# A change to a kernel

A Trainium2 kernel in raw Bass. Each change is traced through the code before it is run; then its result is given, and at the end why.

## The inputs

From the reference program:

~~~python
D_MODEL = 2048
BATCH = 1
SEQ = 256
DEPTH = 1
RET_HEADS = 4
RET_QK_DIM = 64
RET_V_DIM = 128
RET_WIDTH = RET_HEADS * RET_V_DIM
RET_CHUNK = 128
RET_COLS = 2 * RET_HEADS * RET_QK_DIM + 2 * RET_WIDTH
RWKV_HEADS = 8
RWKV_HEAD_DIM = 64
RWKV_WIDTH = RWKV_HEADS * RWKV_HEAD_DIM
RWKV_DECAY_RANK = 96
RWKV_A_RANK = 96
RWKV_GATE_RANK = 256
RWKV_GN_EPS = 64e-5
RWKV_COLS = 3 * RWKV_WIDTH + RWKV_DECAY_RANK + RWKV_A_RANK + RWKV_GATE_RANK
MOBA_HEADS = 8
MOBA_HEAD_DIM = 128
MOBA_WIDTH = MOBA_HEADS * MOBA_HEAD_DIM
MOBA_BLOCK = 256
MOBA_TOPK = 3
MOBA_Q_CHUNK = 32
MOBA_COLS = 3 * MOBA_WIDTH
NEG_INF = -1e30
MIX_WIDTH = RET_WIDTH + RWKV_WIDTH + MOBA_WIDTH
IN_COLS = RET_COLS + RWKV_COLS + MOBA_COLS
D_FF = 5632
CONV_WIDTH = 3
NORM_EPS = 1e-6
D_MIX = D_MODEL
D_FOURIER = D_MIX // 2
N_FOURIER_GROUPS = 4
FOURIER_GROUP = D_FOURIER // N_FOURIER_GROUPS
D_MLSTM = D_MIX - D_FOURIER
N_MLSTM_HEADS = 4
HEAD_V = D_MLSTM // N_MLSTM_HEADS
HEAD_QK = HEAD_V // 2
def setup_inputs(seed=0):
    out = dict(first_inputs(seed))
    for name, value in second_inputs(seed + 1).items():
        if name != "x":
            out[name + "_2"] = value
    return out
def setup_inputs(seed=0):
    import zlib
    import numpy as np
    out = dict(_drawn_inputs(seed))
    spreads = {}
    factors = {'rwkv_w_up': 8.0,
     'rwkv_a0': 8.0,
     'rwkv_k_k': 8.0,
     'rwkv_k_a': 8.0,
     'rwkv_ln_w': 8.0,
     'rwkv_ln_b': 8.0,
     'ffn_conv_b': 8.0,
     'norm_mix': 3.687,
     'norm_ffn': 3.528,
     'norm1_w_2': 8.0,
     'mlstm_norm_w_2': 28.191,
     'norm2_w_2': 8.0,
     'b_conv_2': 8.0,
     'norm_f_w_2': 7.708}
    for name, (base, spread) in spreads.items():
        noise = np.random.default_rng([zlib.crc32(name.encode()), seed]).standard_normal(out[name].shape)
        drawn = base * np.exp(spread * noise) if base else spread * noise
        out[name] = __import__('jax').numpy.asarray(drawn.astype(out[name].dtype))
    for name, factor in factors.items():
        out[name] = (out[name] * factor).astype(out[name].dtype)
    return out
~~~

## The kernel

This version passes the check below. Parts that the changes do not touch are left out, as marked.

~~~python
from contextlib import ExitStack, contextmanager
import numpy as np
import concourse.bass as bass
from concourse import mybir
F32 = mybir.dt.float32
F32R = mybir.dt.float32r
ALU = mybir.AluOpType
ACT = mybir.ActivationFunctionType
AX_X = mybir.AxisListType.X
P = 128
S = 256
D = 2048
KT = D // P
DFF = 5632
NFF = DFF // 512
SLAB = 1024
RING = 4
GS = KT // 2
# ... lines 19 to 26 left out
DOWN_HALF = NFF * 4
B2 = B1_DOWN + 2 * DOWN_HALF
# ... lines 29 to 40 left out
NCOLS = _at
# ... lines 42 to 49 left out
N_KEPT = TABS["id64"][0] + TABS["id64"][1]
# ... lines 51 to 64 left out
    at = {}
# ... lines 66 to 77 left out
    at = {}
    for u, spot in zip(range(*units), spots):
# ... lines 80 to 94 left out
        at, n = TABS[name]
# ... lines 96 to 125 left out
        self.n, self.i, self.per, self.last = {}, None, {}, None
    def up(self, sem):
        self.n[sem] = self.n.get(sem, 0) + 1
        v = self.n[sem]
        self.last = (sem, v if self.i is None else v + self.per.get(sem, 0) * self.i)
        return sem, 1
    @contextmanager
    def loop(self, eng, count, per):
        before = dict(self.n)
# ... lines 135 to 137 left out
        for sem in set(self.n) | set(per):
# ... lines 139 to 141 left out
        self.i, self.per, self.last = None, {}, None
# ... lines 143 to 149 left out
        self.step = new("step")
# ... lines 151 to 175 left out
        self.dft_out = new("dft_out")
# ... lines 177 to 205 left out
        self.kept = new("kept")
# ... lines 207 to 219 left out
        self.m_out = new("m_out")
        self.m_ready = new("m_ready")
        self.masked = new("masked")
        self.mix_hi = new("mix_hi")
        self.mix_split = new("mix_split")
# ... lines 225 to 285 left out
        self.y_gated = new("y_gated")
# ... lines 287 to 290 left out
def build(nc, wstream, adastream, x_in, cols_in, conv_in, tabs_in, rw_in, wg_in, out):
    ctx = ExitStack()
    with ctx:
        sem = Semaphores(nc, ctx)
# ... lines 295 to 306 left out
        raw, _ = sb("raw", [P, RING, SLAB])
        whi, _ = sb("whi", [P, RING, SLAB], F32R)
        wlo, _ = sb("wlo", [P, RING, SLAB], F32R)
        hi_h, _ = sb("hi_h", [P, KT * S + 128], F32R)
        lo_h, _ = sb("lo_h", [P, KT * S + 128], F32R)
        hhi, mhi = (hi_h[:, a:a + KT * S].rearrange("p (k s) -> p k s", s=S) for a in (0, 32))
        hlo, mlo = (lo_h[:, a:a + KT * S].rearrange("p (k s) -> p k s", s=S) for a in (0, 32))
        gshi, gs_at = sb("gshi", [P, 2, 4, S], F32R)
        gslo, _ = sb("gslo", [P, 2, 4, S], F32R)
        ada_raw, _ = sb("ada_raw", [P, 2, 2048])
        acc, _ = sb("acc", [P, 2, 2, 256])
        cols, _ = sb("cols", [P, NCOLS])
        conv, _ = sb("conv", [P, 2, NFF, 32])
        modc, _ = sb("modc", [P, 192])
        cact, _ = sb("cact", [P, 32])
        tabs, _ = sb("tabs", [P, N_KEPT])
        colA, _ = sb("colA", [P, 16])
        mu1, _ = sb("mu1", [P, 20])
        cw, _ = sb("cw", [P, 32])
        small, _ = sb("small", [P, 256])
        rstd, _ = sb("rstd", [P, S])
        stat, _ = sb("stat", [P, 8])
        gain2, _ = sb("gain2", [P, 16])
        pc, _ = sb("pc", [P, 16])
        xT, _ = sb("xT", [P, KT, S])
        arena, _ = sb("arena", [P, 15, 1024])
        gT = arena[:, 0:11, :].rearrange("p a (b s) -> p (a b) s", s=S)
        gsf, _ = sb("gs_pages", [P, 4, 1024], F32, offset=gs_at)
# ... lines 335 to 342 left out
        def page(i):
            if i < 15:
                return arena[:, i, :]
            if i < 19:
                return xT[:, 4 * (i - 15):4 * (i - 14), :].rearrange("p a s -> p (a s)")
            return gsf[:, i - 19, :]
        def tiles(i):
            return page(i).rearrange("p (a s) -> p a s", s=S)
# ... lines 351 to 384 left out
        MOBA = [(7, 8, 9, 14), (10, 1, 5, 2)]
# ... lines 386 to 388 left out
        def pe_mix1(pe, st, mm, part, spot):
            def group(g, k0=0, k1=GS, kks=(0, 1)):
# ... lines 391 to 393 left out
                if k1 == GS and kks[-1] == 1:
                    st["free"][pair_of(g)] = (sem.rw_mixed, 4) if g < 4 else (sem.kept, g - 3)
            halves_done = [0]
# ... lines 397 to 401 left out
            for e, g in enumerate(LEAVING[:3]):
                st["free"][pair_of(g)] = (sem.rw_mixed, e + 1)
# ... lines 404 to 460 left out
            for t in range(4):
                def scores_of(src, banks, signal):
                    for h in range(2):
                        for kind, right in enumerate((4, 0)):
                            for b in range(2):
                                tok = slice(b * P, (b + 1) * P)
                                ins = mm(banks[h][:, kind * S + b * P:kind * S + (b + 1) * P],
                                   tiles(src)[rows(h), t, tok], tiles(right)[rows(h), t, tok], True, True)
# ... lines 469 to 480 left out
                for m in range(4):
                    b, h = divmod(m, 2)
# ... lines 483 to 493 left out
                for l in range(1, 6):
# ... lines 495 to 510 left out
                    if l == 2:
                        spot()
# ... lines 513 to 530 left out
                for cc in range(2):
                    o = bank[(6, 4)[cc]]
                    r = rows(cc)
                    for h in range(2):
                        for b in range(2):
                            m = 2 * b + h
                            ch = slice(t * P + h * 64, t * P + h * 64 + 64)
                            bt, kh, vt = (halves(pg)[r, b, ch] for pg in (9, 10, 7))
# ... lines 539 to 543 left out
                spot()
            for c in range(1, 4):
# ... lines 546 to 550 left out
                for h in range(2):
                    for t in range(4):
                        m = mstate[rows(h), (c - 1) % 2, t, :]
                        ins = mm(bank[4 + h][rows(h), t * 64:t * 64 + 64], m,
                           tiles(0)[rows(h), t, c * 64:c * 64 + 64], True, True)
# ... lines 556 to 567 left out
            spot()
# ... lines 569 to 574 left out
            pe.wait_ge(sem.kept, 3)
            for h in range(4):
# ... lines 577 to 583 left out
                mm(o[:, 0:S], tiles(18)[r, 2 + tq, 0:P], tiles(18)[r, tq, :], True)
                mm(o[:, S:S + P], tiles(18)[r, 2 + tq, P:S], tiles(18)[r, tq, P:S], True, True).then_inc(sem.ret_scores, 1)
# ... lines 586 to 594 left out
            spot()
# ... lines 596 to 601 left out
            def moba_scores(n):
                q, k, _, _ = MOBA[n]
                for h in range(4):
                    o = bank[(6, 4, 5, 6)[h]]
                    if h == 0:
                        pe.wait_ge(sem.kept, 5 + 3 * n)
# ... lines 608 to 612 left out
                    mm(o[:, 0:P], tiles(q)[:, h, 0:P], tiles(k)[:, h, 0:P], True)
                    mm(o[:, P:P + S], tiles(q)[:, h, P:S], tiles(k)[:, h, :], True, True).then_inc(sem.mo_scores, 1)
# ... lines 615 to 623 left out
            def moba_values(n):
                v = halves(MOBA[n][2])
                pe.wait_ge(sem.mo_pt, 4 * n + 4)
                pe.wait_ge(sem.kept, 6 + 3 * n)
# ... lines 628 to 635 left out
            spot()
# ... lines 637 to 641 left out
            spot()
            fill(8)
            spot()
# ... lines 645 to 649 left out
            spot()
            moba_values(1)
            spot()
        def act_mix1(act, copy, fn, his):
            def kept(g, dst, f=ACT.Copy, scale=1.0):
                act.wait_ge(sem.slab_used, (g + 1) * GS)
                nc.scalar.activation(page(dst), flat(g % 2), f, scale=scale).then_inc(sem.kept, 1)
            act.wait_ge(sem.mu1_ready, 1)
            for e, g in enumerate(LEAVING):
                his(0, LEFT_AT[e] + 3)
                act.wait_ge(sem.slab_used, LEFT_AT[e])
                for j in range(4):
                    c = 4 * g + j
                    ins = fn(tiles(g)[:, j, :], pair(pair_of(g))[:, j, :], ACT.Identity, scale=mu1[:, c:c + 1])
# ... lines 664 to 666 left out
            fn(tiles(3)[:, 0, :], tiles(3)[:, 0, :], ACT.Tanh).then_inc(sem.lora_act, 1)
            fn(halves(3)[:, 1, :], halves(3)[:, 1, :], ACT.Sigmoid).then_inc(sem.lora_act, 1)
            act.wait_ge(sem.lora_pe, 1)
            for j in range(4):
                ins = fn(tiles(4)[:, j, :], pair(2)[:, j, :], ACT.Sigmoid, bias=col("w0", j))
                if j == 3:
                    ins.then_inc(sem.lora_out, 1)
            his(G_TQK * GS + 3, G_TQK * GS + 7)
            act.wait_ge(sem.lora_pe, 2)
            for j in range(4):
                ins = fn(tiles(5)[:, j, :], pair(2)[:, j, :], ACT.Sigmoid, bias=col("a0", j))
                if j == 3:
                    ins.then_inc(sem.lora_out, 1)
            his(G_TQK * GS + 7, G_TQK * GS + 8)
# ... lines 681 to 685 left out
            his(G_TQK * GS + 8, G_TQK * GS + 9)
            act.wait_ge(sem.lora_pe, 3)
            copy(page(6), flat(2)).then_inc(sem.lora_out, 1)
            act.wait_ge(sem.kk0, 1)
            fn(page(11), page(10), ACT.Square).then_inc(sem.kk_sq, 1)
            his(G_TQK * GS + 9, G_TQK * GS + 10)
            act.wait_ge(sem.kk_ms, 1)
            fn(page(11), page(11), ACT.Sqrt).then_inc(sem.kk_sd, 1)
            his(G_TQK * GS + 10, G_TQK * GS + 11)
            kept(G_TQK, 18)
            for n in range(8):
# ... lines 697 to 701 left out
                copy(halves(7 + n // 2)[:, n % 2, :], bank[(6, 4, 5)[n % 3]]).then_inc(sem.turned_out, 1)
            ahead = [G_TV * GS + 3]
            def upto(f):
                his(ahead[0], G_TV * GS + f + 3)
                ahead[0] = G_TV * GS + f + 3
            for t in range(4):
                f = 8 * t
                upto(f + 2)
                if t in (1, 2):
                    kept(*((G_TV, 21), (G_TG, 22, ACT.Silu))[t - 1])
                for l in range(1, 6):
                    act.wait_ge(sem.u_done, 5 * t + l)
                    copy(UM, bank[4].rearrange("p (m t) -> p m t", t=P)).then_inc(sem.u_out, 1)
                    upto(f + 2 + l)
                act.wait_ge(sem.tx, t + 1)
                copy(WZ, bank[4].rearrange("p (m t) -> p m t", t=P), scale=-1.0).then_inc(sem.wz, 1)
                upto(f + 8)
                act.wait_ge(sem.qy, t + 1)
                copy(tiles(15)[:, t, :], bank[5][:, S:2 * S]).then_inc(sem.y_out, 1)
                act.wait_ge(sem.fh, t + 1)
                for cc in range(2):
                    ins = copy(HM[:, t, cc::2, :], bank[(6, 4)[cc]][:, P:2 * P].rearrange("p (b v) -> p b v", v=64))
                    if cc:
                        ins.then_inc(sem.h_out, 1)
            kept(G_MQ0, 7, scale=P ** -0.5)
            kept(G_MK0, 8)
            upto(32 + 5)
            act.wait_ge(sem.yc, 1)
            fn(page(4), page(15), ACT.Square).then_inc(sem.yc_sq, 1)
            upto(32 + 6)
            act.wait_ge(sem.gn_ms, 1)
            fn(page(4), page(4), ACT.Sqrt).then_inc(sem.gn_sd, 1)
            upto(32 + 8)
            act.wait_ge(sem.ret_values, 1)
            copy(page(13), flat(2))
            nc.scalar.activation(page(0), flat(2), ACT.Square).then_inc(sem.ret_sq, 1)
            kept(G_MV0, 9)
            upto(32 + 9)
# ... lines 740 to 751 left out
            def moba_turned(n, h):
                act.wait_ge(sem.mo_turned, 4 * n + h + 1)
                copy(scores[:, h, :], bank[(6, 4, 5, 6)[h]][:, 0:384]).then_inc(sem.mo_pt, 1)
            def moba_out(n):
                act.wait_ge(sem.mo_values, n + 1)
                copy(page(MOBA[n][3]), flat(2)).then_inc(sem.mo_out, 1)
            def mixed_hi(k):
                act.wait_ge(*((sem.ret_out, 1), (sem.rw_out, 1), (sem.mo_out, 1), (sem.mo_out, 2))[k])
                copy(mhi[:, 4 * k:4 * k + 4, :], tiles(MIXED1[k])).then_inc(sem.mix_hi, 1)
            upto(32 + 11)
            moba_exp(0)
            upto(32 + 13)
            for h in range(4):
                moba_turned(0, h)
            upto(32 + 14)
            moba_out(0)
            upto(32 + 16)
            kept(G_MQ1, 10, scale=P ** -0.5)
            upto(32 + 24)
            kept(G_MK1, 1)
            upto(32 + 28)
            moba_exp(1)
            upto(32 + 30)
            for h in range(4):
                moba_turned(1, h)
            upto(32 + 32)
            kept(G_MV1, 5)
            for k in range(3):
                mixed_hi(k)
            moba_out(1)
            mixed_hi(3)
        def dve_mix1(dve, at, st, tt, ts, stt, unit_rows):
# ... lines 784 to 786 left out
            for e, g in enumerate(LEAVING):
                if e == 3:
                    unit_rows()
                dve.wait_ge(sem.rw_self, e + 1)
                for j in range(4):
                    c = 4 * g + j
                    t = tiles(g)[:, j, :]
                    stt(t[:, 1:S], pair(pair_of(g))[:, j, 0:S - 1], col("mu", c), t[:, 1:S], ALU.mult, ALU.add).then_inc(*at.up(sem.rw_mixed if j == 3 else sem.step))
            unit_rows()
            V.memset(page(12), 1.0).then_inc(*at.up(sem.step))
            one = at.last
            for j in range(4):
                ts(tiles(10)[:, j, :], tiles(1)[:, j, :], col("k_k", j), None, ALU.mult).then_inc(*at.up(sem.kk0 if j == 3 else sem.step))
# ... lines 800 to 806 left out
            tt(page(4), page(7), page(4), ALU.subtract).then_inc(*at.up(sem.clx))
            unit_rows()
            dve.wait_ge(sem.lora_out, 2)
            for j in range(4):
                ts(tiles(12)[:, j, :], tiles(5)[:, j, :], col("k_a", j), mu1[:, 16 + j:17 + j], ALU.mult, ALU.add).then_inc(*at.up(sem.step))
# ... lines 812 to 816 left out
            for j in range(4):
                ts(tiles(13)[:, j, :], tiles(13)[:, j, :], col("r_k", j), None, ALU.mult).then_inc(*at.up(sem.rk_ready if j == 3 else sem.step))
# ... lines 819 to 821 left out
            V.tensor_copy(pc[:].rearrange("p (t c) -> p t c", c=4),
                               tiles(8).rearrange("p t (c s) -> p t c s", s=64)[:, :, :, 63]).then_inc(*at.up(sem.cl_used))
# ... lines 824 to 844 left out
            for t in range(4):
                unit_rows()
# ... lines 847 to 860 left out
                tt(TT, eye, MT, ALU.subtract).then_inc(*at.up(sem.step))
                dve.wait_ge(sem.mt_turned, t + 1)
                tt(TM, eye, bank[6].rearrange("p (m t) -> p m t", t=P), ALU.subtract).then_inc(*at.up(sem.t_ready))
                dve.wait_ge(*at.last)
                tt(MT, L1T, level(1), ALU.mult).then_inc(*at.up(sem.mt))
                for l in range(1, 6):
# ... lines 867 to 869 left out
                    if l == 3:
                        unit_rows()
                    dve.wait_ge(sem.d_done, 5 * t + l)
                    if l < 5:
                        tt(TM, TM, bank[5].rearrange("p (m t) -> p m t", t=P), ALU.subtract).then_inc(*at.up(sem.step))
                    tt(TT, TT, bank[6].rearrange("p (m t) -> p m t", t=P), ALU.subtract).then_inc(*at.up(sem.t_ready))
                dve.wait_ge(sem.y_out, t + 1)
                tt(tiles(0)[:, t, :], tiles(0)[:, t, :], bank[5][:, 0:S], ALU.add).then_inc(*at.up(sem.qy_add))
# ... lines 878 to 886 left out
            for c in range(1, 4):
                dve.wait_ge(sem.chain, c)
                for h in range(2):
                    r, ps = rows(h), bank[4 + h][rows(h), :].rearrange("p (k t v) -> p k t v", k=2, v=64)
                    y = tiles(15)[r, :, c * 64:c * 64 + 64]
# ... lines 892 to 899 left out
                if c == 1:
                    unit_rows()
# ... lines 902 to 905 left out
            unit_rows()
# ... lines 907 to 914 left out
            unit_rows()
# ... lines 916 to 942 left out
            for j in range(4):
                y = tiles(15)[:, j, :]
                ts(y, y, col("ln_w", j), col("ln_b", j), ALU.mult, ALU.add).then_inc(*at.up(sem.step))
            moba_norm(0)
            unit_rows()
# ... lines 948 to 956 left out
            dve.wait_ge(sem.kept, 3)
            tt(page(13), page(13), page(22), ALU.mult).then_inc(*at.up(sem.ret_out))
            unit_rows()
            unit_rows()
# ... lines 961 to 963 left out
            for k, pg in enumerate(MIXED1):
                dve.wait_ge(sem.mix_hi, k + 1)
                tt(mlo[:, 4 * k:4 * k + 4, :], tiles(pg), mhi[:, 4 * k:4 * k + 4, :].bitcast(F32),
                   ALU.subtract).then_inc(*at.up(sem.mix_split))
                if k == 0:
                    unit_rows()
        MQ, MK, MV, MU, MG, MY, MF = 0, 1, (2, 3), (4, 5), (6, 7), (8, 9), (10, 11)
        ORDER2 = ("q", "k", "v0", "u0", "v1", "u1", "g0", "g1")
        KEPT2 = {"q": MQ, "k": MK, "v0": MV[0], "v1": MV[1], "u0": MU[0], "u1": MU[1], "g0": MG[0], "g1": MG[1]}
        MIXED2 = (MF[0], MF[1], MY[0], MY[1])
        def kept2(name):
            return 9 + ORDER2.index(name) + 1
# ... lines 976 to 981 left out
        row_c, row_m, row_b, row_s = (tiles(14)[:, k, :] for k in range(4))
# ... lines 983 to 988 left out
        floor_ = page(22)[:, 512:1024]
        hsq, hrms = page(13)[:, 0:512], page(13)[:, 512:768]
        mask_f, mask_b = page(20)[:, S:2 * S], page(20)[:, 0:S]
        def pe_mix2(pe, st, mm, part, spot):
            def slot(g, s):
                part(B2 + g * GS, g % 2, 2 * s, 2 * s + 2, "tok" if ORDER2[g][0] in "vu" else None,
                     (sem.h_ready, 16, 1) if g == 0 else None)
                if s == 3:
                    st["free"][g % 2] = (sem.kept, 10 + g)
# ... lines 998 to 1003 stand in the diff
                    pe.wait_ge(sem.rows_out, 3)
                    pe.wait_ge(sem.x_ready, 12)
                else:
                    pe.wait_ge(sem.m_out, h)
                for jb in range(2):
                    mm(bank[4][:, jb * S:(jb + 1) * S], tiles(MK)[:, h, jb * P:(jb + 1) * P], tiles(MQ)[:, h, :],
                       jb == 0)
                for bk, row in ((5, row_m), (6, row_s)):
                    for d in range(2):
                        r = 32 * d + h
                        ins = mm(bank[bk][:, d * S:(d + 1) * S], ident[BOTH, r:r + 1].broadcast_to([64, P]), row[BOTH, :],
                           d == 0, True)
                        if bk == 6 and d:
                            ins.then_inc(sem.head_made, 1)
            def head_den(h):
                pe.wait_ge(sem.p_made, h + 1)
                for n, (pp, jb, q, d) in enumerate(PARTS):
                    ins = mm(bank[5][:, d * S + q.start:d * S + q.stop], ones, pp, n == 0, True)
                    if n == 3:
                        ins.then_inc(sem.den_made, 1)
            def head_values(h):
                pe.wait_ge(sem.c_made, h + 1)
                pe.wait_ge(sem.kept, kept2("v0" if h < 2 else "v1"))
                v = halves(MV[h // 2])
                for t in range(2):
                    ch = slice((h % 2) * S + t * P, (h % 2) * S + (t + 1) * P)
                    mm(bank[4][:, t * S:(t + 1) * S], v[:, 0, ch], pf0, t == 0, False)
                    ins = mm(bank[4][:, t * S:(t + 1) * S], v[:, 1, ch], pb1, False, True)
                    if t:
                        ins.then_inc(sem.hval, 1)
            def head_rms(h):
                pe.wait_ge(sem.hsq, h + 1)
                for t in range(2):
                    ins = mm(bank[5][:, 0:S], ones, hsq[:, t * S:(t + 1) * S], t == 0, t == 1)
                    if t:
                        ins.then_inc(sem.hsum, 1)
            def fourier_tokens(n):
                pe.wait_ge(sem.kept, kept2(("u0", "u1")[n // 2]))
                if n:
                    pe.wait_ge(sem.dft_out, 3 * n)
                else:
                    pe.wait_ge(sem.m_out, 3)
                for dt in range(2):
                    for tb in range(2):
                        c = (n % 2) * S + dt * P
                        ins = mm(bank[(4, 5)[dt]], halves(MU[n // 2])[:, tb, c:c + P], dft[:, tb, :], tb == 0, tb == 1)
                        if tb:
                            ins.then_inc(sem.dft_done, 1)
            def fourier_channels(n):
                pe.wait_ge(sem.dft_out, 3 * n + 2)
                a = halves(12)
                for o in range(2):
                    for dt in range(2):
                        for cs in range(2):
                            ins = mm(bank[6][:, o * S:(o + 1) * S], dft[:, dt, cs * S + o * P:cs * S + (o + 1) * P],
                               a[:, dt, cs * S:(cs + 1) * S], o == 0 and dt == 0 and cs == 0, dt == 1 and cs == 1)
                            if o and dt and cs:
                                ins.then_inc(sem.dft_done, 1)
            for s in range(4):
                slot(0, s)
# ... lines 1064 to 1074 left out
            slot(1, 0)
            slot(1, 1)
# ... lines 1077 to 1082 left out
                        ins.then_inc(sem.rows_made, 1)
            slot(1, 2)
            slot(1, 3)
            slot(2, 0)
            pe.wait_ge(sem.rows_out, 1)
            for tb in range(2):
                ins = mm(bank[5][:, tb * 64:(tb + 1) * 64], row_c[BOTH, tb * P:(tb + 1) * P], ident[BOTH, 0:64],
                   tb == 0, True)
                if tb:
# ... lines 1092 to 1124 stand in the diff
                act.wait_ge(sem.slab_used, B2 + (g + 1) * GS)
                f, scale = (ACT.Sigmoid, 1.0) if name[0] == "g" else (ACT.Copy, P ** -0.5 if name == "q" else 1.0)
                nc.scalar.activation(page(KEPT2[name]), flat(g % 2), f, scale=scale).then_inc(sem.kept, 1)
            def ahead(g, s, n=2):
                n0 = B2 + g * GS + 2 * s + 3
                his(n0, n0 + n)
            def head(h, s):
                if s == 0:
                    act.wait_ge(sem.head_made, h + 1)
                    fn(floor_, bank[6], ACT.Exp).then_inc(sem.floor_made, 1)
                    act.wait_ge(sem.masked, h + 1)
                    for n, (pp, jb, q, d) in enumerate(PARTS):
                        ins = fn(pp, pp, ACT.Exp, bias=ccol[:, jb, 4 * d + h:4 * d + h + 1])
                        if n == 3:
                            ins.then_inc(sem.p_exp, 1)
                if s == 2:
                    act.wait_ge(sem.hval, h + 1)
                    fn(hsq, bank[4], ACT.Square).then_inc(sem.hsq, 1)
                if s == 3:
                    act.wait_ge(sem.hms, h + 1)
                    fn(hrms, hrms, ACT.Sqrt).then_inc(sem.hsd, 1)
            def fourier_a(n):
                for dt in range(2):
                    act.wait_ge(sem.dft_done, 3 * n + dt + 1)
                    a = halves(12)[:, dt, :]
                    copy(a[:, 0:S], bank[4 + dt][:, 0:S])
                    copy(a[:, S:2 * S], bank[4 + dt][:, S:2 * S], scale=-1.0).then_inc(sem.dft_out, 1)
            def fourier_y(n):
                act.wait_ge(sem.dft_done, 3 * n + 3)
                copy(halves(MF[n // 2])[:, n % 2, :], bank[6]).then_inc(sem.dft_out, 1)
            act.wait_ge(sem.tables2_landed, 48)
            copy(wg_hi, small[:]).then_inc(sem.wg_hi, 1)
            for s in range(4):
                ahead(0, s)
            kept("q")
            ahead(1, 0)
            act.wait_ge(sem.f_abs, 1)
            fn(f_abs, f_abs, ACT.Exp).then_inc(sem.f_exp, 1)
            act.wait_ge(sem.f_exp, 1)
            fn(f_abs, f_abs, ACT.Ln, bias=1.0).then_inc(sem.f_ln, 1)
            for s in range(1, 4):
                ahead(1, s)
            kept("k")
# ... lines 1168 to 1202 stand in the diff
            tt(wg_lo, small[:], wg_hi.bitcast(F32), ALU.subtract).then_inc(*at.up(sem.wg_ready))
            V.memset(page(22)[:, 0:256], 0.0).then_inc(*at.up(sem.step))
            V.memset(page(21)[:, 512:768], 1.0).then_inc(*at.up(sem.step))
            V.memset(page(21)[:, 768:1024], 0.0).then_inc(*at.up(sem.step))
            unit_rows()
            one, zero = page(21)[BOTH, 512:768], page(21)[FWD, 768:1024]
            dve.wait_ge(sem.gates, 1)
            tt(gate_in, bank[5][:, 0:32].rearrange("p (b c) -> p b c", c=16),
               col("bgates", 0, 16).unsqueeze(1).broadcast_to([P, 2, 16]), ALU.add).then_inc(*at.up(sem.step))
# ... lines 1212 to 1216 left out
            stt(f_abs, f_min, 2.0, gate_in[:, :, 8:16], ALU.mult, ALU.subtract).then_inc(*at.up(sem.f_abs))
            dve.wait_ge(sem.f_ln, 1)
            tt(gate_tok[:, 1].rearrange("p b (d x) -> p b d x", d=2)[:, :, :, 0:4],
               f_min.rearrange("p b (d x) -> p b d x", d=2), f_abs.rearrange("p b (d x) -> p b d x", d=2),
               ALU.subtract).then_inc(*at.up(sem.gt_ready))
            unit_rows()
# ... lines 1223 to 1226 left out
            tt(row_b[BWD], row_b[BWD], gf[BWD], ALU.subtract).then_inc(*at.up(sem.step))
            tt(row_c[FWD], gi[FWD], row_b[FWD], ALU.subtract).then_inc(*at.up(sem.step))
# ... lines 1229 to 1238 left out
            stt(row_s[FWD], row_b[FWD], -1.0, row_m[FWD], ALU.mult, ALU.subtract).then_inc(*at.up(sem.step))
            tt(row_s[BWD], row_b[BWD], row_m[BWD], ALU.subtract).then_inc(*at.up(sem.step))
# ... lines 1241 to 1245 left out
            unit_rows()
            for k in range(4):
                scaled("norm_final", sem.x_ready, rstd1_w, k)
            unit_rows()
            def head(h, s):
                if s == 0:
                    dve.wait_ge(sem.head_made, h + 1)
                    m = bank[5]
                    tt(pf0[:, 0:P], m[:, 0:P], mask_f[:, 0:P], ALU.add).then_inc(*at.up(sem.step))
                    V.tensor_copy(pf0[:, P:S], m[:, P:S]).then_inc(*at.up(sem.step))
                    tt(pf1, m[:, P:S], mask_f[:, 0:P], ALU.add).then_inc(*at.up(sem.step))
                    tt(pb0, m[:, S:S + P], mask_b[:, P:S], ALU.add).then_inc(*at.up(sem.step))
                    tt(pb1, m[:, S:2 * S], mask_b, ALU.add).then_inc(*at.up(sem.masked))
                    dve.wait_ge(sem.p_exp, h + 1)
                    for n, (pp, jb, q, d) in enumerate(PARTS):
                        tt(pp, pp, bank[4][:, jb * S + q.start:jb * S + q.stop], ALU.mult).then_inc(*at.up(sem.p_made if n == 3 else sem.step))
                if s == 1:
                    dve.wait_ge(sem.den_made, h + 1)
                    dve.wait_ge(sem.floor_made, h + 1)
                    stt(inv, bank[5], -1.0, floor_, ALU.mult, ALU.max).then_inc(*at.up(sem.step))
                    dve.wait_ge(*at.last)
                    tt(inv, inv, bank[5], ALU.max).then_inc(*at.up(sem.step))
                    dve.wait_ge(*at.last)
                    V.reciprocal(inv, inv).then_inc(*at.up(sem.step))
                    dve.wait_ge(*at.last)
                    for n, (pp, jb, q, d) in enumerate(PARTS):
                        tt(pp, pp, inv[:, d * S + q.start:d * S + q.stop], ALU.mult).then_inc(*at.up(sem.step))
                    dve.wait_ge(*at.last)
                    tt(pf0[:, 0:P], pf0[:, 0:P], pb0, ALU.add).then_inc(*at.up(sem.step))
                    tt(pb1[:, P:S], pb1[:, P:S], pf1, ALU.add).then_inc(*at.up(sem.c_made))
                if s == 3:
                    dve.wait_ge(sem.hsum, h + 1)
                    ts(hrms, bank[5][:, 0:S], 1.0 / S, EPS, ALU.mult, ALU.add).then_inc(*at.up(sem.hms))
                    dve.wait_ge(sem.hsd, h + 1)
                    V.reciprocal(hrms, hrms).then_inc(*at.up(sem.step))
                    dve.wait_ge(*at.last)
# ... lines 1282 to 1307 stand in the diff
            def slab(n, per=0, i=0, place=None):
                if n >= RING:
                    by_dve, v = lo_signal(n - RING)
                    sp.wait_ge(sem.lo2_ready if by_dve else sem.lo_ready, v + lo_per(n - RING, per) * i)
                place = n if place is None else place
                if n < len(TOGETHER):
                    g, k = TOGETHER[n]
                    place = GS * g + k
                sp.dma_start(raw[:, n % RING, :],
                             wstream[bass.ds(place + per * i, 1), :, :].rearrange("a p n -> (a p) n")
# ... lines 1318 to 1328 left out
            def mixer(n0, n1, first, units, spots):
                at = ada_places(first, units, spots)
                for n in range(n0, n1):
# ... lines 1332 to 1335 left out
            def out_slabs(n0, n1, at):
                for n in range(n0, n1):
# ... lines 1338 to 1396 left out
            sp.wait_ge(sem.mix_split, 4)
# ... lines 1398 to 1403 left out
            for n in range(RING):
                slab(B2 + n)
            sp.wait_ge(sem.slab_used, B2)
# ... lines 1407 to 1411 left out
            mixer(B2 + RING, B2_OUT, B2, MIX_UNITS2, SPOTS2)
# ... lines 1413 to 1422 left out
        def _(pool):
            def stretch(n0, n1, step):
                with pool.Fori(0, (n1 - n0) // RING) as i:
                    for q in range(0, RING, step):
                        pool.wait_ge(sem.hi_ready, n0 + q + 1 + RING * i)
                        nc.gpsimd.tensor_tensor(wlo[:, q, :], raw[:, q, :], whi[:, q, :].bitcast(F32),
                                                     ALU.subtract).then_inc(sem.lo_ready, 1)
            for n0, n1, step in ((0, B1_UP, 1), (B1_UP, B2, 2), (B2, B2_UP, 1), (B2_UP, N_SLABS, 2)):
                stretch(n0, n1, step)
        @block.scalar
        def _(act):
            def copy(out_, in_, scale=1.0):
                return nc.scalar.activation(out_, in_, ACT.Copy, scale=scale)
            def fn(out_, in_, f, **kw):
                return nc.scalar.activation(out_, in_, f, **kw)
            def hi(n, per=0, i=0):
# ... lines 1439 to 1444 left out
                copy(whi[:, q, :], raw[:, q, :]).then_inc(sem.hi_ready, 1)
            next_hi = [0]
            def his(n0, n1):
                for n in range(max(n0, next_hi[0]), n1):
                    hi(n)
                next_hi[0] = max(n1, next_hi[0])
# ... lines 1451 to 1464 left out
            def norm(N, h0=None, squared=0, n0=0, shift=0):
                root(N, squared)
                if h0 is not None:
                    his_h = hhi if N == 2 else mhi
                    for i in range(GS):
# ... lines 1470 to 1475 left out
                        if i == 1 or i >= 3:
                            his(n0, n0 + (4 if i == 1 else i + 2))
            def output(n0, N, h0, shift):
                for g in range(4):
                    his(n0 + g * GS + 3, n0 + (g + 1) * GS + 3)
# ... lines 1481 to 1483 left out
            def gs_hi(n0, b, kk):
# ... lines 1485 to 1488 left out
                copy(gshi[:, kk % 2, :, :], gT[:, 4 * kc:4 * kc + 4, :]).then_inc(sem.gs_hi, 1)
            def ffn(n0, b):
                gb = NFF * b
                more = 2 * GS
                def turn(t, i=None):
                    n1 = n0 + more * t
                    step = 0 if i is None else i
                    for half in range(2):
                        a, z = n1 + half * GS + 3 + (half == 0), n1 + half * GS + 3 + GS
                        if i is None:
                            his(a, z)
# ... lines 1500 to 1505 left out
                        act.wait_ge(sem.slab_used, n1 + (half + 1) * GS + more * step)
# ... lines 1507 to 1509 left out
                        for j in range(4):
                            c = 16 * half + 4 * j
                            ins = fn(tiles(11 + half)[:, j, :], u[:, j, :], ACT.Identity,
# ... lines 1513 to 1515 left out
                    if i is None:
                        his(n1 + more + 3, n1 + more + 4)
                    else:
                        hi(n1 + more + 3, more, i)
# ... lines 1520 to 1526 left out
            def down(n0, b, more):
                def gs(kk):
                    gs_hi(n0, b, kk)
                for half in range(2):
                    kk0 = NFF * half
                    if half == 1:
                        for g, p in enumerate((1, 0)):
                            act.wait_ge(sem.slab_used, n0 + DOWN_HALF - 2 + 2 * g)
                            copy(page(11 + g), flat(p)).then_inc(sem.down_out, 1)
                        gs(kk0 + 1)
                    his(n0 + 4 * kk0 + 3, n0 + 4 * kk0 + 7)
                    with act.Fori(0, 4) as i:
                        for s in range(2):
# ... lines 1540 to 1543 left out
                            copy(gshi[:, kk % 2, :, :], gT[:, bass.ds(4 * (kk % NFF) + 8 * i, 4), :]).then_inc(sem.gs_hi, 1)
# ... lines 1545 to 1549 left out
                    for kk in (kk0 + 9, kk0 + 10):
                        if kk + 1 < 2 * NFF:
                            gs(kk + 1)
                            his(n0 + 4 * kk + 3, n0 + 4 * kk + 7)
                end = n0 + 2 * DOWN_HALF
                his(end - 1, end)
                act.wait_ge(sem.slab_used, end - 4)
                copy(page(11), flat(2)).then_inc(sem.down_out, 1)
                his(end, end + 3)
                for tb in range(2):
# ... lines 1560 to 1563 left out
                    copy(halves(12)[:, tb, :], bank[2 + tb]).then_inc(sem.down_out, 1)
# ... lines 1565 to 1567 left out
            his(0, 2)
            for i in range(GS):
                act.wait_ge(sem.u_ready, i + 1)
                copy(hhi[:, 2 * i:2 * i + 2, :], start_u(i)).then_inc(sem.h_hi, 1)
                his(3 * i + 2, 3 * i + 5)
            act_mix1(act, copy, fn, his)
# ... lines 1574 to 1576 left out
            norm(2, 16, 2, B2, 96)
            act_mix2(act, copy, fn, his)
# ... lines 1579 to 1583 left out
        def _(pe):
            st = {"free": {0: None, 1: None}, "finished": 0}
# ... lines 1586 to 1655 left out
            def spot():
                u, (u0, u1), spots = st["unit"], st["units"], st["spots"]
                assert u == u1 or st["slabs"] == spots[u - u0], (u, st["slabs"])
                if u in st["after_taken"]:
                    pe.wait_ge(sem.sums_taken, st["after_taken"][u])
                if u > u0:
                    finish_rows(u - 1)
                if u == u1:
                    return
                for s in range(2):
                    pe.wait_ge(sem.ada_landed[s], 16 * (u - START_UNITS + 1))
                    ada_half(u, s, ada_raw[:, s, :], bank[7])
                st["unit"] += 1
            def part(n0, p, k0, k1, form=None, h_at=None, kks=(0, 1), h=(hhi, hlo)):
                if k0 == 0 and kks[0] == 0 and st["free"][p]:
                    pe.wait_ge(*st["free"][p])
                for k in range(k0, k1):
                    if h_at and k % h_at[2] == 0:
                        pe.wait_ge(h_at[0], h_at[1] + k // h_at[2] + 1)
                    if form == "tok":
                        slab_tok(n0 + k, p, k, k == 0, k == GS - 1, kks)
                    else:
                        slab(n0 + k, p, h[0][:, 2 * k:2 * k + 2, :], h[1][:, 2 * k:2 * k + 2, :],
                             k == 0, k == GS - 1, kks=kks)
            def sums(N, k):
                pe.wait_ge(sem.sq_ready, 4 * NORMS[N] + k + 1)
                for j in range(4):
                    sq = tiles(13 + k % 2)[:, j, :]
# ... lines 1684 to 1705 left out
            def output(n0, g0, N, x0, h_at):
                for g in range(4):
                    p = (g0 + g) % 2
                    part(n0 + g * GS, p, 0, 4, h_at=h_at if g == 0 else None, h=(mhi, mlo))
# ... lines 1710 to 1712 left out
                    part(n0 + g * GS, p, 4, GS, h_at=h_at if g == 0 else None, h=(mhi, mlo))
                    st["free"][p] = (sem.x_ready, x0 + g + 1)
# ... lines 1715 to 1719 left out
            def up(n0, b, h0, segments):
                done = 0
                gb = NFF * b
                def body(t, i, per, units):
                    for half in range(2):
                        p = 1 - half
                        free = (sem.free_val, sem.free_gate)[half]
                        if i is None and t == 0:
                            pe.wait_ge(*st["free"][p])
                        else:
                            pe.wait_ge(free, gb + t + (0 if i is None else i))
                        for k in range(GS):
                            if units == 1 and half == 1 and k == 2:
                                finish(0, per, 0 if i is None else i)
                            if i is None and t == 0 and half == 0:
                                pe.wait_ge(sem.h_ready, h0 + k + 1)
                            slab(n0 + 2 * GS * t + half * GS + k, p, mhi[:, 2 * k:2 * k + 2, :],
                                 mlo[:, 2 * k:2 * k + 2, :], k == 0, k == GS - 1, 2 * GS * per, 0 if i is None else i)
                        if units == 2:
                            finish(0, units * per, 0 if i is None else i)
                for turns, units in segments:
                    if done == 0:
                        body(0, None, 0, units)
                        done, turns = 1, turns - 1
                    before = st["finished"]
                    with pe.Fori(0, turns) as i:
                        body(done, i, 1, units)
                    st["finished"] = before + units * turns
                    done += turns
            def down(n0, b, N, x0, units):
# ... lines 1750 to 1762 left out
                def turn(pg, p, tbs=(0, 1)):
                    for tb in tbs:
                        for j in range(4):
                            ins = nc.tensor.transpose(pair(p)[:, j, tb * P:(tb + 1) * P],
                                                      halves(pg)[:, tb, j * P:(j + 1) * P], ident)
# ... lines 1768 to 1827 left out
            for n, (g, i) in enumerate(TOGETHER):
# ... lines 1829 to 1838 left out
            output(B1_OUT, MIX1, 1, 0, (sem.mix_split, 0, 2))
            up(B1_UP, 0, 8, [(NFF, 2)])
            down(B1_DOWN, 0, 2, 4, True)
            st["free"] = {0: (sem.x_ready, 8), 1: (sem.x_ready, 8)}
            st.update(unit=MIX_UNITS2[0], units=MIX_UNITS2, spots=SPOTS2, slabs=0, after_taken={MIX_UNITS2[0]: 10})
            pe_mix2(pe, st, mm, part, spot)
            output(B2_OUT, MIX2, 4, 12, (sem.mix_split, 4, 2))
# ... lines 1846 to 1848 left out
        def _(dve):
# ... lines 1850 to 1852 left out
            def tt(o, a, b, op_):
                return V.tensor_tensor(o, a, b, op_)
# ... lines 1855 to 1912 left out
            def unit_rows():
                u = st["spot"]
                st["spot"] += 1
                if u > st["unit"]:
                    rows(u - 1)
# ... lines 1918 to 1939 left out
            def modulated(N, h0, gain, u0, up_at=None):
# ... lines 1941 to 1950 left out
                def low(i):
                    dve.wait_ge(sem.h_hi, h0 + i + 1)
                    for j in range(2):
                        c = 2 * i + j
                        stt(lo_[:, c, :], norm_u(i)[:, j, :], modc[:, shift + c:shift + c + 1],
                            hi_[:, c, :].bitcast(F32), ALU.add, ALU.subtract).then_inc(*at.up(sem.h_ready if j else sem.step))
# ... lines 1957 to 1981 left out
            def lo2(n, per=0, i=0):
# ... lines 1983 to 1986 left out
                tt(wlo[:, q, :], raw[:, q, :], whi[:, q, :].bitcast(F32), ALU.subtract).then_inc(*at.up(sem.lo2_ready))
# ... lines 1988 to 1993 left out
            def gs_lo(b, kk, per=0, i=0):
# ... lines 1995 to 1997 left out
                tt(gslo[:, kk % 2, :, :], src, gshi[:, kk % 2, :, :].bitcast(F32), ALU.subtract).then_inc(*at.up(sem.gs_lo))
            def ffn(n0, b, segments):
                done = 0
                for turns, units, own in segments:
                    u0 = st["unit"]
                    first, last = done == 0, done == NFF - 1
                    with at.loop(dve, turns, {sem.lo2_ready: GS - first, sem.gs_lo: 2 * last, sem.cw_ready: 1, sem.free_val: 1, sem.free_gate: 1,
                                                sem.g_made: 1, sem.acc_ready: units, sem.ada_used: units,
                                                sem.step: own}) as i:
                        n1 = n0 + 2 * GS * done
# ... lines 2008 to 2051 left out
                        tt(gT[:, bass.ds(4 * (done + i), 4), :], tiles(11), tiles(12), ALU.mult).then_inc(*at.up(sem.g_made))
# ... lines 2053 to 2056 left out
            def down(n0, b, gate, x0, units, own):
                def gs(kk, per=0, i=0):
                    gs_lo(b, kk, per, i)
                for half in range(2):
# ... lines 2061 to 2069 left out
                    with at.loop(dve, 4, {sem.gs_lo: 2, sem.lo2_ready: 4, sem.acc_ready: units, sem.ada_used: units,
                                              sem.step: own}) as i:
                        n1 = n0 + 4 * kk0
# ... lines 2073 to 2104 left out
            for i in range(GS):
# ... lines 2106 to 2126 left out
                tt(hlo[:, two, :], u, hhi[:, two, :].bitcast(F32), ALU.subtract).then_inc(*at.up(sem.h_ready))
# ... lines 2128 to 2130 left out
            def output(n0, g0, units, gate):
# ... lines 2132 to 2135 left out
                for g in range(4):
# ... lines 2137 to 2142 left out
                    residual((sem.slab_used, n0 + (g + 1) * GS), (g0 + g) % 2, g, gate)
# ... lines 2144 to 2234 left out
~~~

## The check

Each version is built for the chip and then run in the instruction-level simulator with its race detector on. The run must end, and the outputs must be finite and agree with the reference within bounds. A version can fail by a data race, a semaphore race, a deadlock, NaN or inf, wrong values, a read of memory that it has not written, or a refusal by the build. The simulator fills memory that was never written with NaN and refuses most reads of bytes that still belong to an earlier tile. The race detector takes semaphore waits and drains, with what follows from them, as order. Queue order serves between TensorE's matmuls and transposes, except in the row-tile case below; on another engine it does not order a compute instruction's write after an earlier compute instruction's read, whatever the distance. It also counts as data races, when nothing orders them, two engines on one PSUM bank and 32-partition quadrant, reads included; two matmuls from different row tiles of one tiling mode into one bank and quadrant; and two Pool instructions in which different Q7 cores both read or both write the same 16 partitions, the cores being counted from each operand's start partition. A wait on an engine's compute instruction covers its earlier compute instructions. Most reads of SBUF or PSUM bytes last written under another tensor's name are refused, padding included.

## Change 1, to the kernel above

~~~diff
--- before.py
+++ after.py
@@ -998,6 +998,16 @@
                 st["slabs"] = GS * g + 2 * s + 2
                 if st["slabs"] in SPOTS2:
                     spot()
+            halves_done = [3 * 2 * GS]
+            def advance(n):
+                for _ in range(n):
+                    g, k = divmod(halves_done[0], 2 * GS)
+                    part(B2 + g * GS, g % 2, k // 2, k // 2 + 1, "tok" if ORDER2[g][0] in "vu" else None, None, (k % 2,))
+                    halves_done[0] += 1
+                    st["slabs"] = halves_done[0] // 2
+                    if k == 2 * GS - 1:
+                        st["free"][g % 2] = (sem.kept, 10 + g)
+                        spot()
             def head_scores(h):
                 if h == 0:
                     pe.wait_ge(sem.kept, kept2("k"))
@@ -1092,33 +1102,42 @@
                     ins.then_inc(sem.ccol, 1)
             for s in range(1, 4):
                 slot(2, s)
-            for h, g in enumerate((3, 4, 5)):
-                for s, step in enumerate((head_scores, head_den, head_values, head_rms)):
-                    slot(g, s)
-                    step(h)
-            slot(6, 0)
+            for h in range(3):
+                head_scores(h)
+                advance(6)
+                head_den(h)
+                advance(5)
+                head_values(h)
+                advance(1)
+                head_rms(h)
+                advance(4)
+            pe.wait_ge(sem.m_out, 3)
             fourier_tokens(0)
-            slot(6, 1)
+            advance(2)
             fourier_channels(0)
+            advance(1)
             pe.wait_ge(sem.dft_out, 3)
             head_scores(3)
-            slot(6, 2)
+            advance(7)
             head_den(3)
-            slot(6, 3)
+            advance(6)
             head_values(3)
-            slot(7, 0)
+            advance(1)
             head_rms(3)
-            slot(7, 1)
+            advance(4)
             pe.wait_ge(sem.m_out, 4)
             fourier_tokens(1)
-            slot(7, 2)
+            advance(3)
             fourier_channels(1)
+            advance(1)
             fourier_tokens(2)
-            slot(7, 3)
+            advance(3)
             fourier_channels(2)
+            advance(1)
+            fourier_tokens(3)
+            advance(3)
+            fourier_channels(3)
             spot()
-            fourier_tokens(3)
-            fourier_channels(3)
         def act_mix2(act, copy, fn, his):
             def kept(name):
                 g = ORDER2.index(name)
@@ -1168,35 +1187,48 @@
             for s in range(4):
                 ahead(2, s)
             kept("v0")
+            def upto(f):
+                n1 = B2 + 3 * GS + f // 2 + 4
+                his(n1 - 4, n1)
             for h, g in enumerate((3, 4, 5)):
-                for s in range(4):
-                    ahead(g, s)
-                    head(h, s)
+                f = 2 * GS * h
+                upto(f)
+                head(h, 0)
+                upto(f + 10)
+                head(h, 2)
+                upto(f + 12)
+                head(h, 3)
+                upto(f + 15)
                 kept(ORDER2[g])
-            ahead(6, 0)
+            f = 3 * 2 * GS
             fourier_a(0)
-            ahead(6, 1)
+            upto(f + 2)
             fourier_y(0)
+            upto(f + 3)
             head(3, 0)
-            ahead(6, 2)
-            ahead(6, 3)
+            upto(f + 14)
+            kept("g0")
+            upto(f + 16)
             head(3, 2)
-            kept("g0")
-            ahead(7, 0)
+            upto(f + 17)
             head(3, 3)
-            ahead(7, 1)
+            upto(f + 21)
             fourier_a(1)
-            ahead(7, 2)
+            upto(f + 23)
             fourier_y(1)
             fourier_a(2)
-            ahead(7, 3)
+            upto(f + 28)
             fourier_y(2)
+            fourier_a(3)
+            upto(f + 31)
             kept("g1")
-            fourier_a(3)
+            def mixed_hi(k):
+                act.wait_ge(*((sem.dft_out, 6 * k + 6) if k < 2 else (sem.y_gated, k - 1)))
+                copy(mhi[:, 4 * k:4 * k + 4, :], tiles(MIXED2[k])).then_inc(sem.mix_hi, 1)
+            mixed_hi(0)
             fourier_y(3)
-            for k, pg in enumerate(MIXED2):
-                act.wait_ge(*((sem.dft_out, 12) if k < 2 else (sem.y_gated, k - 1)))
-                copy(mhi[:, 4 * k:4 * k + 4, :], tiles(pg)).then_inc(sem.mix_hi, 1)
+            for k in range(1, 4):
+                mixed_hi(k)
         def dve_mix2(dve, at, st, tt, ts, stt, unit_rows, scaled):
             V = nc.vector
             dve.wait_ge(sem.wg_hi, 1)
@@ -1282,26 +1314,30 @@
                     for t in range(2):
                         stt(tiles(MY[h // 2])[:, 2 * (h % 2) + t, :], bank[4][:, t * S:(t + 1) * S],
                             col("mlstm_norm", 2 * h + t), hrms, ALU.mult, ALU.mult).then_inc(*at.up(sem.m_out if t else sem.step))
+            def mixed_lo(k):
+                dve.wait_ge(sem.mix_hi, 4 + k + 1)
+                tt(mlo[:, 4 * k:4 * k + 4, :], tiles(MIXED2[k]), mhi[:, 4 * k:4 * k + 4, :].bitcast(F32),
+                   ALU.subtract).then_inc(*at.up(sem.mix_split))
+            def gated(n):
+                dve.wait_ge(sem.kept, kept2(("g0", "g1")[n]))
+                tt(page(MY[n]), page(MY[n]), page(MG[n]), ALU.mult).then_inc(*at.up(sem.y_gated))
             for h in range(3):
                 head(h, 0)
                 head(h, 1)
                 unit_rows()
                 head(h, 3)
+            unit_rows()
             head(3, 0)
             head(3, 1)
-            unit_rows()
             head(3, 3)
             unit_rows()
-            for n in range(2):
-                dve.wait_ge(sem.kept, kept2(("g0", "g1")[n]))
-                if n == 0:
-                    dve.wait_ge(*at.last)
-                tt(page(MY[n]), page(MY[n]), page(MG[n]), ALU.mult).then_inc(*at.up(sem.y_gated))
+            dve.wait_ge(*at.last)
+            gated(0)
+            mixed_lo(0)
             unit_rows()
-            for k, pg in enumerate(MIXED2):
-                dve.wait_ge(sem.mix_hi, 4 + k + 1)
-                tt(mlo[:, 4 * k:4 * k + 4, :], tiles(pg), mhi[:, 4 * k:4 * k + 4, :].bitcast(F32),
-                   ALU.subtract).then_inc(*at.up(sem.mix_split))
+            gated(1)
+            for k in range(1, 4):
+                mixed_lo(k)
         @block.sync
         def _(sp):
             st = {"unit": 0}
~~~

### Trace

1. The hunks, in order.
- `advance(n)` counts half slabs from 48; it touches `part`, `st["free"]`, `st["slabs"]` and `spot()`.
- The PE schedule spreads groups 3 to 7 in half-slab portions between the head and Fourier steps on banks 4, 5 and 6. `fourier_tokens(3)` moves before the last `spot()`.
- ACT replaces `ahead(g, s)` with `upto(f)`. `kept("g0")`, `fourier_a(3)` and `mixed_hi` move.
- DVE gains `mixed_lo` and `gated`, one `unit_rows()` moves, and `mixed_lo(0)` goes before the last `unit_rows()`.

2. PE half-slab count. GS = 8, so a group has 16 halves. Each of heads 0 to 2 advances 6+5+1+4 = 16, which covers groups 3, 4 and 5. The rest is 2+1+7+6 = 16 for group 6, then 1+4+3+1+3+1+3 = 16 for group 7. The counter ends at 128 = 8·16, so every half is issued once.

3. Are the spots consistent? `spot()` now fires at slab counts 32, 40, 48, 56 and 64, plus the final call, which makes six. DVE has three `unit_rows()` in the loop, one before `head(3, 0)`, one after `head(3, 3)` and one after `mixed_lo(0)`, also six, as before the change. `SPOTS2` is in left-out lines, so the assertion itself cannot be settled here.

4. Fourier and mixing signals. `dft_out` gains three per n, and `mixed_hi(0)` waits for 6, which is n = 0 and 1 complete. `mixed_hi(1)` waits for 12, after `fourier_y(3)`. `fourier_tokens(3)` waits for 9, which `fourier_y(2)` supplies before `fourier_a(3)`. `mixed_lo(0)` waits for `mix_hi` 5, which `mixed_hi(0)` gives. These counts close.

5. ACT's `upto`. The lines are `n1 = B2 + 3 * GS + f // 2 + 4` and `his(n1 - 4, n1)`. `his` is `for n in range(max(n0, next_hi[0]), n1)`, then `next_hi[0] = max(n1, next_hi[0])`. It does not fill below `n0`. Does every call begin at or below `next_hi`?
- `ahead(2, 3)` has n0 = B2+16+6+3 = B2+25 and ends at B2+27, so `next_hi` = B2+27.
- `upto(0)` is `his(B2+24, B2+28)`. It does 27; `next_hi` = B2+28.
- `head(0, 0)` calls no `his`.
- `upto(10)` has n1 = B2+24+5+4 = B2+33 and is `his(B2+29, B2+33)`. The range starts at max(29, 28) = 29. Slab B2+28 never gets its `hi`.

6. The remaining calls, relative to B2+24. The ends are 4, 9, 10, 11; 12, 17, 18, 19; 20, 25, 26, 27; then 29, 29, 35, 36, 36, 38, 39, 42, 43. A gap appears where an end jumps by more than 4. 4→9 drops index 4, 12→17 drops 12, 20→25 drops 20, and 29→35 drops 29 and 30. Five slabs are dropped in all. The old `ahead` calls each moved two slabs and left no gap.

7. What follows at slab B2+28? Pool handles B2 to B2_UP with step 1: `pool.wait_ge(sem.hi_ready, n0 + q + 1 + RING * i)`, then reads `raw[:, q, :]` and `whi[:, q, :]`. Its wait for slab B2+28 asks for B2+29 increments. ACT has made B2+28 (slabs 0 to B2+27), so the increment of `hi(B2+29)` meets it. That instruction read another ring slot.
Pool has no wait on the load of the raw slab. The only printed link from the DMA to Pool is through the ACT instruction for the same slab, which is missing. `hi(B2+29)` speaks for its own slot. The waits inside `hi` are left out, but the Trainium skill's DMA page says that DMAs, even on one queue, do not complete in order and that each slot in flight needs its own semaphore. So a wait for the B2+29 load does not order the B2+28 load. The SP load into the slot and Pool's read of `raw` are unordered.

8. Could another chain order them? SP issues that load after `lo_ready` for B2+24, which orders the load after an older Pool read but not its completion before the new one. PE's `slab_used` concerns slabs already consumed. No printed line supplies the order. The stale `whi` of B2+24 is also used for B2+28, which shifts rounding more than magnitude, since `wlo` is formed as raw minus that same `whi`.

9. Does the run stop before this point? With one slab dropped, Pool's slab n waits for `hi(n+1)`. After `upto(10)`, indices 5 to 8 are asked for. `hi` of index 8 reuses the slot of index 4, which PE can finish because index 4's Pool step was released by `hi` of index 5. So the run passes the first gap. At lag 2 and 3 the same holds: index k needs k−4 used, which needs `hi` of k−4+lag, below k. After the gap of two at `upto(f + 14)` with f = 48 the lag is 5. `hi` of index k needs k−4 used, and that needs `hi` of k+1: a cycle. A hang follows, certain but much later, in group 6 or 7.

10. DVE's shifted `unit_rows()`. It comes before `head(3, 0)` and PE's spot at the end of group 5 comes before `head_scores(3)`, so that part is plausible; `rows` is left out. `gated(0)` keeps `dve.wait_ge(*at.last)` before it, and `gated(1)` writes the other page after the same wait. That closes.

11. PE bank use. `fourier_tokens(0)` writes banks 4 and 5 after `pe.wait_ge(sem.m_out, 3)`, when head 2's reads are over. `head_scores(3)` follows `dft_out` 3. `fourier_tokens(2)` and `(3)` wait for 6 and 9. Bank 6 in `fourier_channels(3)` is covered by the `dft_out` chain. No new bank conflict is found.

12. Ranking. The dropped `hi(B2+28)` comes first: Pool's read of the ring slot is not ordered with the DMA that fills it. The hang from the accumulated count is certain but comes later, unless the simulator reports only how the run ended. The forecast is a data race on `raw`, with deadlock as the second candidate.

Verdict before the run: it fails with a data race (chance of passing: 5 in 100).

### Result

The version deadlocked.

~~~text
DeadlockException: Deadlock detected!
simulate(): machine quiescent with 41 timeline(s) still parked — deadlock:
  core 0 I-11823: parked on SemWait { wait: SyncWait { sync_type: semaphore, id: 180, ant_name: Some("lo_ready"), wait_mode: sem_ge_imm, wait_value: Some(319), wait_reg: None }, receive_overhead_ns: 29 }
  core 0 I-118
~~~

## Trying a fix

Steps 5, 6 and 9 found it. The cut message shows a wait for `lo_ready` 319, likely slab B2+50, index 26, which Pool cannot reach after `his(n1 - 4, n1)` skips slabs. A repair must start each fill at `next_hi`; the start inside `upto` serves every call.

~~~diff
--- before.py
+++ after.py
@@ -1190,5 +1190,5 @@
             def upto(f):
                 n1 = B2 + 3 * GS + f // 2 + 4
-                his(n1 - 4, n1)
+                his(B2, n1)
             for h, g in enumerate((3, 4, 5)):
                 f = 2 * GS * h
~~~

`his` takes the larger of B2 and `next_hi`, so every slab gets its `hi` once and the last call ends at B2+67, where `output` resumes. Each end asks only for slabs that PE consumes before its next need of ACT, recounted for all calls. The remaining risk is `unit_rows()` moved before `head(3, 0)`, whose waits are left out, or a race that the hang hid; a pass is the likelier outcome. Chance of passing: 85 in 100.

The patched version passed the check.

The run confirms that the patched version ends with right values and no reported race; it was not run on a chip. The patch cures the fault: every slab gets its `hi`, and the portions of the change stay. It gives up nothing of the change. The calls to `his` could also carry exact starts. The run bears out the moved `unit_rows()` only together with the rest. The index 26 rests on left-out layout lines, as "likely" says.

## Why change 1 failed

`his` begins at `max(n0, next_hi[0])`, so a start above `next_hi[0]` silently skips slabs. The rule comes from the code. Before the change each `ahead` call named a range of two slabs that began where the last one's range ended, which protected these lines. A chip would hang too (not run), because no increment can meet these waits. The Trainium skill's page on debugging hangs lists unsatisfiable semaphore waits as a cause.

The trace in hindsight. Steps 5, 6 and 9 hold and decide the case. Step 12 ranked them wrongly, on the strength of step 7. Step 7 said "a wait for the B2+29 load does not order the B2+28 load" while the waits inside `hi` were left out. It took the Trainium skill's rule on DMA completion as proof of a missing order, without knowing which semaphore and value `hi` waits on. If that is one cumulative count, a full value could cover the earlier load as well. The run reported no race. Whatever the standing of that order, the patched version has no such gap.

Step 12 then put this possible race above a hang that step 9 had called certain. Step 9 left the place at "group 6 or 7". The printed counts fix it: Pool's step for index 26 needs the `hi` of index 31, and the ring cannot reach that one before index 27 is done. That is group 6, inside `advance(7)`.

To carry over. When a change replaces uniform look-ahead calls with jumps to a target, list the successive ends against the window start that the helper uses, and check that every item is issued once. Where consumers wait on counts, follow the accumulated shortfall until it exceeds what the ring allows, and rank that certain hang above a race that depends on unseen waits.
